# A change to a kernel

A Trainium2 kernel in raw Bass. Each change is traced through the code before it is run; then its result is given, and at the end why.

## The inputs

From the reference program:

~~~python
D_MODEL = 1024
BATCH = 1
SEQ = 256
DEPTH = 2
DEC_BATCH = 8
DEC_SEQ = 1
PAST_LEN = 2048
PAGE_SIZE = 128
D_MIX = D_MODEL
D_CONV = D_MIX // 2
D_LRU = D_MIX - D_CONV
N_LRU_HEADS = 8
LRU_HEAD_DIM = D_LRU // N_LRU_HEADS
SHORT_CONV_W = 3
LRU_CONV_W = 4
LRU_C = 8.0
D_IN = 3 * D_CONV + 2 * D_LRU
N_MEM = 256
N_MEM_HEADS = 4
MEM_HEAD_DIM = D_MODEL // N_MEM_HEADS
D_FF = 2816
N_EXPERTS = 8
TOP_K = 2
D_FF_EXPERT = 1408
N_DENSE = (DEPTH + 1) // 2
N_MOE = DEPTH // 2
EPS = 1e-6
kernel_name = 'hybrid_shortconv_rglru_xattn_moe_step'
~~~

The reference program's inputs, by name, type and shape:

~~~text
x_prompt: float32 [1, 256, 1024]
x_sample: float32 [8, 1, 1024]
state_shortconv: float32 [2, 8, 2, 512]
state_lru_conv: float32 [2, 8, 3, 512]
state_lru_h: float32 [2, 8, 512]
cache_mem_k: float32 [2, 8, 256, 4, 256]
cache_mem_v: float32 [2, 8, 256, 4, 256]
mem_prompt: float32 [1, 256, 1024]
norm_mix: float32 [2, 1024]
w_in: float32 [2, 1024, 2560]
w_short_conv: float32 [2, 3, 512]
w_lru_conv: float32 [2, 4, 512]
b_lru_conv: float32 [2, 512]
w_lru_a: float32 [2, 8, 64, 64]
b_lru_a: float32 [2, 512]
w_lru_x: float32 [2, 8, 64, 64]
b_lru_x: float32 [2, 512]
lru_lambda: float32 [2, 512]
norm_conv_out: float32 [2, 512]
norm_lru_out: float32 [2, 512]
w_mix_out: float32 [2, 1024, 1024]
norm_xattn: float32 [2, 1024]
norm_mem: float32 [2, 1024]
w_q: float32 [2, 1024, 1024]
w_k: float32 [2, 1024, 1024]
w_v: float32 [2, 1024, 1024]
w_o: float32 [2, 1024, 1024]
norm_ffn: float32 [2, 1024]
w_ff_gate: float32 [1, 1024, 2816]
w_ff_up: float32 [1, 1024, 2816]
w_ff_down: float32 [1, 2816, 1024]
w_router: float32 [1, 1024, 8]
w_moe_gate: float32 [1, 8, 1024, 1408]
w_moe_up: float32 [1, 8, 1024, 1408]
w_moe_down: float32 [1, 8, 1408, 1024]
norm_final: float32 [1024]
~~~

## The kernel

This version passes the check below. Parts that the changes do not touch are left out, as marked.

~~~python
import concourse.bass as bass
from concourse import mybir
from contextlib import ExitStack
import numpy as np
D = 1024
KT = D // 128
SEQ, DEC = 256, 8
T = SEQ + DEC
DEPTH = 2
G = 4
NZ = 20
MEM = 256
MT = MEM // 128
HEADS, HT = 4, 2
FF, FFT = 2816, 22
E, FE = 8, 1408
# ... lines 17 to 19 left out
RAWS = 4
CW = 3072
DNW = 2816
DW = 2048
DQ = 256
# ... lines 25 to 31 stand in the diff
IN_AT, V_AT, K_AT, MIX_AT, Q_AT, O_AT = (0, 61), (10, 71), (14, 75), (18, 78), (22, 82), (26, 86)
K_NEXT, GU0, DOWN0, DOWN_END, MOE0 = 30, 31, 53, 61, 90
def places(l):
    return IN_AT[l], V_AT[l], K_AT[l], MIX_AT[l], Q_AT[l], O_AT[l]
def expert_parts():
# ... lines 37 to 45 left out
    for e in range(2):
        for b in range(2):
            at = 0
            for n in (3, 3, 3, 2):
                out.append((12 + 2 * e + b, at, n, 512))
# ... lines 51 to 57 stand in the diff
def halves(k):
    if k >= MOE0:
        c = 2 * ((k - MOE0) % PAIR_CHUNKS)
        w0, w1 = (n * w for _, _, n, w in PARTS[c:c + 2])
# ... lines 62 to 71 stand in the diff
PK = {}
_at = 0
# ... lines 74 to 79 left out
def build(nc, x_in, mem_in, pk_in, dense_in, gu_in, down_in, moe_in, lru_in, router_in, cache_in,
# ... lines 81 to 83 left out
    ALU, ACT, AX = mybir.AluOpType, mybir.ActivationFunctionType, mybir.AxisListType
    ctx = ExitStack()
    with ctx:
        def sb(name, shape, dt=f32):
            return ctx.enter_context(nc.sbuf_tensor(name, shape, dt))
        def sem(name):
# ... lines 90 to 96 stand in the diff
        pk = sb("pk", [128, DEPTH, NPK])
        ones = sb("ones", [128, 128])
        ident = sb("ident", [128, 128])
        epsb = sb("epsb", [128, 1])
# ... lines 101 to 104 left out
        rt = sb("rt", [128, T])
# ... lines 106 to 111 left out
        def at(name, offset, shape, dt=f32):
            size = int(np.prod(shape[1:])) * (2 if dt == bf16 else 4)
            assert offset + size <= AREA * 4, name
            return nc.alloc_sbuf_tensor_at(name, shape, dt, offset=base + offset)
# ... lines 116 to 119 left out
        spare = at("spare", 0, [128, 2, DW])
# ... lines 121 to 126 left out
        sq = at("sq", 40960, [128, KT, T])
# ... lines 128 to 130 left out
        hf = at("hf", 71040, [128, KT, T])
        qt = at("qt", 40960, [128, KT, T])
        sq_d = at("sq_d", 71040, [128, KT, T])
        xq = at("xq", 61696, [128, 2, KT, T], f32r)
        qm = at("qm", 49408, [128, KT, DEC, 32])
# ... lines 136 to 139 left out
        o_s = at("o_s", 75008, [128, D])
# ... lines 141 to 157 left out
        sgm = [at(f"sgm{i}", o, [128, 512]) for i, o in enumerate((22240, 77120))]
# ... lines 159 to 164 stand in the diff
        lt = at("lt", 34592, [128, 3, E])
# ... lines 166 to 185 left out
        gs = at("gs", 80544, [128, 2])
# ... lines 187 to 192 stand in the diff
        s_par, s_lruw, s_small, s_kv, s_y, s_rw = (sem(n) for n in (
            "params_in", "lru_w_in", "small_out", "kv_out", "y_out", "router_in"))
        x_h, x_l, m_h, m_l, rm_done, rc_mm, rc_cp, gate_s = (sem(n) for n in (
            "stage_in_hi", "stage_in_lo", "mem_hi", "mem_lo", "mem_rstd", "mem_rstd_col_mm", "mem_rstd_col",
            "gate_scaled"))
        consts, dve_c = sem("consts"), sem("dve_chain")
        n_sq, n_ss, n_rt, n_h, n_hi, n_lo = (sem(n) for n in (
            "norm_squares", "norm_sum", "norm_root", "norm_scaled", "norm_hi", "norm_lo"))
        xc_done, gates_mm, gates_act, gate_a, u_w, u_sq = (sem(n) for n in (
            "xc_done", "gates_mm", "gates_act", "lru_a_done", "lru_w_done", "lru_root"))
        gelu_done, sm_done, lruw_zero = sem("gelu_done"), sem("small_ready"), sem("lru_w_zero")
        sc_mm, sc_max, sc_exp, sc_nrm, pt_mm, pt_cp, ov_mm, at_hi, at_lo = (sem(n) for n in (
            "score_mm", "score_max", "score_exp", "probs_ready", "probs_t_mm", "probs_t_ready", "attn_mm",
            "attn_hi", "attn_lo"))
# ... lines 207 to 212 stand in the diff
        cache_used, zeros, cx_done = sem("cache_used"), sem("masks_zeroed"), sem("short_conv_input")
        silu_done, ff_h = sem("silu_done"), sem("ff_h_ready")
        tk_mm, tk_cp, wr_ready, lg_mm, lg_cp, lt_mm, rk_in, rk_mm, route = (sem(n) for n in (
            "tok_major_mm", "tok_major_copied", "router_split", "logits_mm", "logits_copied", "logits_t_mm",
            "rank_in", "rank_mm", "routed"))
        g_in, g_exp, sp_in, sp_exp, ya_done, gs_cp = (sem(n) for n in (
            "gate_diff", "gate_exp", "softplus_in", "softplus_exp", "ya_ready", "slot_gate_ready"))
        oh_ready, ga_mm, ga_hi, ga_lo, oht_mm, oht_cp = (sem(n) for n in (
            "onehot_ready", "gather_mm", "gather_hi", "gather_lo", "onehot_t_mm", "onehot_t_ready"))
        xs_cp, tok_ss, tok_rt, sel_id = (sem(n) for n in (
            "ffn_in_samples", "token_sums", "token_roots", "slot_select_ident"))
        moe_out = sem("moe_blocks_evicted")
        m_silu, hx_mm, hx_h, hx_l, y_h, scat_mm, scat_add = (sem(n) for n in (
            "moe_silu", "moe_ht_mm", "moe_ht_hi", "moe_ht_lo", "moe_y_hi", "scatter_mm",
            "scatter_added"))
        class Chain:
            def __init__(self, eng, s):
                self.eng, self.sem, self.n, self.off = eng, s, 0, 0
            def __call__(self, ins):
                ins.then_inc(self.sem, 1)
                self.n += 1
            def wait(self):
                self.eng.wait_ge(self.sem, self.n + self.off)
        SQUARED = ["mix0", "mem", "co0", "lo0", "xattn0", "ffn0", "mix1", "co1", "lo1", "xattn1", "ffn1", "fin"]
        NORMS = [name for name in SQUARED if name != "ffn1"]
        order = {name: i for i, name in enumerate(NORMS)}
# ... lines 239 to 246 stand in the diff
            return ps[:, 0:2, :].rearrange("p a (k c) -> p (a k) c", c=128)[:, :, 4 * g:4 * g + 100:33]
        block = ctx.enter_context(nc.Block())
        SPLITS = ["g0", "g1", "fin"]
# ... lines 250 to 259 left out
        def nh_of(name, k):
            return KT * SPLITS.index(name) + k
        def pair_of(name, k):
            return 4 * SPLITS.index(name) + k
        def sq_of(name, k):
            n = 0
            for q in SQUARED:
                if q == name:
                    return n + k
                n += 1 if q[:2] in ("co", "lo") else 4
        @block.sync
        def _(sp):
            def load(src, off, k, width):
                if k >= RAWS:
                    sp.wait_ge(lo_done, off * 2 + (2 * k - 6))
                sp.dma_start(raw[:, k % RAWS, 0:width], src).then_inc(raw_full[k % RAWS], 16)
            def looped(src, k0, count, width):
                full = count // RAWS
                with sp.Fori(0, full) as i:
                    for u in range(RAWS):
                        load(src(i * RAWS + u), i * RAWS, k0 + u, width)
# ... lines 281 to 288 stand in the diff
            load(dense_in[0], 0, 0, DW)
            for j in range(4):
                sp.dma_start(x[:, 2 * j:2 * j + 2], x_in[:, 2 * j:2 * j + 2]).then_inc(s_x[j], 16)
            load(dense_in[1], 0, 1, DW)
            load(dense_in[2], 0, 2, DW)
# ... lines 294 to 296 left out
            for l in range(DEPTH):
                IN, V, KX, MIX, Q, O = places(l)
                used = CACHES * l
                d0 = (0, K_NEXT + 1)[l]
                first = 0 if l else RAWS
                looped(lambda j: dense_in[j + (first + d0)], IN + first, O - IN - first, DW)
# ... lines 303 to 319 stand in the diff
                    load(dense_in[K_NEXT], 0, K_NEXT, DW)
                    looped(lambda j: gu_in[j], GU0, 22, DW)
# ... lines 322 to 327 left out
            sp.wait_ge(route, 1)
            rounds = sp.value_load(cnt_i[0:1, 0:1], min_val=1, max_val=3)
            with sp.Fori(0, rounds) as r:
                with sp.Fori(0, 3) as p:
                    for u in range(RAWS, RAWS + PAIR_CHUNKS):
# ... lines 333 to 342 stand in the diff
            def fold_step(name, buf, j):
                pool.wait_ge(n_sq, sq_of(name, j + 1))
                fold_chain(pool.tensor_tensor(buf[:, 2 * j], buf[:, 2 * j], buf[:, 2 * j + 1], ALU.add))
                fold_chain.wait()
                if j:
                    ins = pool.tensor_tensor(buf[:, 0], buf[:, 0], buf[:, 2 * j], ALU.add)
                    if j == 1:
                        fold_chain(ins)
                    else:
                        ins.then_inc(n_fold, 1)
# ... lines 353 to 367 left out
            for l in range(DEPTH):
                IN, V, KX, MIX, Q, O = places(l)
# ... lines 370 to 431 left out
        def _(act):
# ... lines 433 to 448 left out
            def load_table(function, c=0):
                act.activation(warm[:, c:c + 1], epsb[:], function)
            def square(dst, src):
                act.activation(dst, src, ACT.Square).then_inc(n_sq, 1)
# ... lines 453 to 459 stand in the diff
                    act.activation(dst[:, k:k + 2], src(k), ACT.Copy).then_inc(n_hi, 1)
            def stage_hi(name, dst, k):
                act.activation(dst[:, k], x[:, k], ACT.Copy, scale=stage_gain(name, k)).then_inc(x_h, 1)
            def mem_hi(l, ks):
                for k in ks:
                    c = PK["g_mem"] + k
                    act.activation(m_hi[:, k], memn[:, k], ACT.Copy, scale=pk[:, l, c:c + 1]).then_inc(m_h, 1)
            def x_square(k, j, buf):
                def body():
                    act.wait_ge(evac, k + 1)
                    square(buf[:, 2 * j:2 * j + 2], x[:, 2 * j:2 * j + 2])
                return body
            def attn_hi(l, h):
                act.wait_ge(ov_mm, HEADS * l + h + 1)
                act.activation(a_hi[:, HT * h:HT * h + 2, 0:SEQ], ps[:, 2 + h % 2, :].rearrange(
                    "p (a t) -> p a t", a=2), ACT.Copy).then_inc(at_hi, 1)
# ... lines 476 to 489 left out
            for l in range(DEPTH):
                IN, V, KX, MIX, Q, O = places(l)
                P = pk[:, l, :]
# ... lines 493 to 581 left out
                def exps(h):
                    act.wait_ge(sc_max, HEADS * l + h + 1)
                    for t in range(2):
                        act.activation(pr[h % 2][:, t], ps[:, 4 + h % 2, t * MEM:(t + 1) * MEM], ACT.Exp,
                                       bias=stat[:, 2 * h + t:2 * h + t + 1],
# ... lines 587 to 606 stand in the diff
                def ffn_in(j):
                    def body():
                        act.wait_ge(evac, O + j + 1)
# ... lines 610 to 678 left out
            rounds = act.value_load(cnt_i[0:1, 0:1], min_val=1, max_val=3)
            with act.Fori(0, rounds) as r:
                with act.Fori(0, 4) as p:
                    it = r * 4 + p
# ... lines 683 to 689 left out
                    def after(i):
                        act.wait_ge(pe_done, off * 2 + (2 * MOE0 + i + 1))
                    def part_hi(i):
                        hi(off, MOE0 + i // 2, i % 2)
                    def gate(n):
                        e, b = n // 6, n % 6 // 2
                        w = block_w(n)
                        act.wait_ge(moe_out, it * PAIR_BLOCKS + (n + 2))
                        if n == 0:
                            act.wait_ge(gs_cp, it + 1)
                        act.activation(sgm[(3 * e + b) % 2][:, 0:w], ps[:, n % 4, 0:w], ACT.Silu,
# ... lines 701 to 708 stand in the diff
                            if n < 12:
# ... lines 710 to 716 left out
                        if i in (37, 39, 41):
                            gather_hi(it + 1, ((i - 37) // 2,))
# ... lines 719 to 728 stand in the diff
            chain = Chain(dve, dve_c)
# ... lines 730 to 732 left out
            def lo(off, k, s):
                c, w = halves(k)[s]
                m = 2 * k + s
                dve.wait_ge(hi_done, off * 2 + (m + 1))
                dve.tensor_tensor(wlo[m % 4][:, 0:w], raw[:, k % RAWS, c:c + w], whi[m % 4][:, 0:w].bitcast(f32),
                                  ALU.subtract).then_inc(lo_done, 1)
# ... lines 739 to 813 left out
            for l in range(DEPTH):
                IN, V, KX, MIX, Q, O = places(l)
# ... lines 816 to 918 left out
                keys(l, K_OF[l][0], KX).then_inc(evac, 1)
# ... lines 920 to 922 left out
                for i, j in enumerate(K_OF[l][1:]):
                    step(0, KX + 1 + i, lambda: keys(l, j, KX + 1 + i))
                def add_x(k, j):
                    return dve.tensor_tensor(x[:, 2 * j:2 * j + 2], x[:, 2 * j:2 * j + 2], banks(k, T), ALU.add)
                for j in range(4):
                    step(0, MIX + j, lambda: add_x(MIX + j, j),
                         lambda: stage_lo(f"xattn{l}", xq[:, 0], xq[:, 1], (2 * j, 2 * j + 1)))
                root_reciprocal(f"xattn{l}")
                for j in range(4):
                    step(0, Q + j, lambda: dve.scalar_tensor_tensor(
                        out=qt[:, 2 * j:2 * j + 2], in0=banks(Q + j, T), scalar=1.0 / 16, in1=over_pair(rstd),
                        op0=ALU.mult, op1=ALU.mult), split=j < 2)
                dve.wait_ge(evac, O)
                dve.wait_ge(zeros, 2 * l + 1)
                for h in range(HEADS):
                    ins = dve.tensor_copy(
                        qm[:].rearrange("p j b c -> p j (b c)")[:, HT * h:HT * h + HT, 8 * h:8 * h + 232:33],
                        qt[:, HT * h:HT * h + HT, SEQ:T])
                    if h < HEADS - 1:
                        chain(ins)
                ins.then_inc(qm_ready, 1)
                def score_max(h):
                    dve.wait_ge(sc_mm, HEADS * l + h + 1)
                    chain(dve.tensor_reduce(stat[:, 8 + 2 * (h % 2):10 + 2 * (h % 2)],
                                            ps[:, 4 + h % 2, :].rearrange("p (t m) -> p t m", t=2), AX.X, ALU.max))
                    chain.wait()
                    dve.tensor_scalar(stat[:, 2 * h:2 * h + 2], stat[:, 8 + 2 * (h % 2):10 + 2 * (h % 2)], -1.0, None,
                                      ALU.mult).then_inc(sc_max, 1)
                def normalised(h):
                    dve.wait_ge(sc_exp, 2 * (HEADS * l + h) + 2)
                    chain(dve.reciprocal(stat[:, 24 + 2 * h:26 + 2 * h], stat[:, 16 + 2 * h:18 + 2 * h]))
                    chain.wait()
                    for t in range(2):
                        ins = dve.tensor_scalar(pr[h % 2][:, t], pr[h % 2][:, t], stat[:, 24 + 2 * h + t:25 + 2 * h + t],
                                                None, ALU.mult)
                    ins.then_inc(sc_nrm, 1)
                def turned(h):
                    dve.wait_ge(pt_mm, HEADS * l + h + 1)
                    dve.tensor_copy(ptr[h % 2][:], ps[:, 6 + h % 2, :].rearrange("p (m t) -> p m t", m=2))\
                       .then_inc(pt_cp, 1)
                def attn_lo(h):
                    dve.wait_ge(at_hi, 6 * l + h + 1)
                    dve.tensor_tensor(a_lo[:, HT * h:HT * h + 2, 0:SEQ],
                                      ps[:, 2 + h % 2, :].rearrange("p (a t) -> p a t", a=2),
# ... lines 967 to 988 stand in the diff
                    dve.tensor_copy(
# ... lines 990 to 1007 stand in the diff
                    if l:
# ... lines 1009 to 1014 left out
                    if l and j == 0:
# ... lines 1016 to 1019 left out
                        dve.tensor_tensor(wr_lo[:, :, 0:E], rw[:], wr_hi[:, :, 0:E].bitcast(f32),
                                          ALU.subtract).then_inc(wr_ready, 1)
                    if l and j == 1:
# ... lines 1023 to 1029 stand in the diff
                        dve.tensor_copy(sel[0:DEC, 2, 0:128], ident[0:DEC]).then_inc(sel_id, 1)
                if l == 0:
                    stage_lo("ffn0", a_hi, a_lo, range(KT))
                    step(0, K_NEXT, lambda: keys(1, 0, K_NEXT))
                    root_reciprocal("ffn0")
                    dve.wait_ge(s_kv, 32)
                    def gated(off, j, last=False):
                        k = GU0 + j
                        dve.wait_ge(pe_done, off * 2 + (2 * k + 1))
# ... lines 1039 to 1048 left out
                        ins = dve.tensor_tensor(h_lo[:, off + j, :], hff[k % 2][:], h_hi[:, off + j, :].bitcast(f32),
# ... lines 1050 to 1059 left out
                    def down_out(j):
                        k = DOWN0 + j
                        chain(dve.tensor_tensor(dsc[:], ps[:, 2 * (k % 2), 0:T], rstd[:], ALU.mult))
                        chain.wait()
# ... lines 1064 to 1070 stand in the diff
            dve.wait_ge(lt_mm, 1)
            chain.wait()
            for i, w in enumerate((128, 128, 2 * DEC)):
                chain(dve.tensor_copy(lt[0:w, i], ps[0:w, 1, i * E:(i + 1) * E]))
# ... lines 1075 to 1157 left out
            with dve.Fori(0, rounds) as r:
                with dve.Fori(0, 4) as p:
# ... lines 1160 to 1169 left out
                    def slot_values():
                        dve.wait_ge(oht_mm, it + 1)
                        for u in range(2):
# ... lines 1173 to 1175 left out
                            ins = dve.tensor_reduce(rs[:, u:u + 1], got[:, :, 128 + 2 * E:SEL], AX.XY, ALU.add)
# ... lines 1177 to 1181 left out
                    def scattered(f0, f1):
                        for f in range(f0, f1):
                            dve.wait_ge(scat_mm, it * 8 + (f + 1))
                            dve.tensor_tensor(x[:, f], x[:, f], ps[:, 4 + f % 4, 0:T], ALU.add).then_inc(scat_add, 1)
                    def part_lo(i):
                        lo(off, MOE0 + i // 2, i % 2)
                    def hidden(n):
                        e, b = n // 6, n % 6 // 2
                        w = block_w(n)
                        dve.wait_ge(m_silu, it * 6 + (3 * e + b + 1))
                        dve.wait_ge(pe_done, off * 2 + (2 * MOE0 + BLOCK_END[n] + 1))
                        dve.scalar_tensor_tensor(out=hm[:, b * 512:b * 512 + w], in0=ps[:, n % 4, 0:w],
                                                 scalar=rs[:, e:e + 1], in1=sgm[(3 * e + b) % 2][:, 0:w], op0=ALU.mult,
# ... lines 1195 to 1205 stand in the diff
                        if BLOCK_END[n] == i and n < 12 and n % 2:
                            hidden(n)
                            if n == 1:
                                one_hots(it + 1)
# ... lines 1210 to 1215 left out
                        if i in (37, 39, 41):
                            gather_lo(it + 1, ((i - 37) // 2,))
                        if i == 47:
                            gather_lo(it + 1, (3,))
                        part_lo(i + 4)
                        if i == 45:
                            scattered(0, 4)
                    scattered(4, 8)
            root_reciprocal("fin")
            for k in range(KT):
                dve.scalar_tensor_tensor(out=hf[:, k], in0=x[:, k], scalar=col(0, "g_fin", k), in1=rstd[:],
                                         op0=ALU.mult, op1=ALU.mult).then_inc(n_h, 1)
        @block.tensor
        def _(pe):
# ... lines 1230 to 1233 left out
            def chunk(off, k, body):
                if not isinstance(off, int) or k >= 2:
                    pe.wait_ge(evac, off + (k - 1))
                for s in range(2):
                    pe.wait_ge(lo_done, off * 2 + (2 * k + s + 1))
                    body(k, s).then_inc(pe_done, 1)
# ... lines 1240 to 1260 left out
            def first_chunk(k, ready, m_h, m_l, w, beside=None):
                pe.wait_ge(lo_done, 2 * k + 2)
                if k >= 2:
                    pe.wait_ge(evac, k - 1)
                for p in range(4):
                    if beside and p == 3:
                        beside()
                    ready(p)
                    for s in range(2):
                        for i in (2 * p, 2 * p + 1):
                            last = slab(k, s, i, m_h, m_l, w)
                        if p == 3:
                            last.then_inc(pe_done, 1)
# ... lines 1274 to 1282 left out
            def down(k, s):
                h = (2 * k + s) % 4
                for i in range(11 * s, 11 * s + 11):
                    if k == DOWN0 and i == FFT - 2:
                        pe.wait_ge(ff_h, 1)
                    c = (i - 11 * s) * 128
# ... lines 1289 to 1302 stand in the diff
                pe.matmul(ps[:, 4, 0:w], ones[:], src[:, 0], start=True, stop=False)
                pe.wait_ge(n_sq, sq_of(name, 4))
                pe.matmul(ps[:, 4, 0:w], ones[:], src[:, 6], start=False, stop=False)
                pe.matmul(ps[:, 4, 0:w], ones[:], src[:, 7], start=False, stop=True).then_inc(n_ss, 1)
            def group_sum(name, src):
                pe.wait_ge(n_fold, FOLDED.index(name) + 1)
                pe.wait_ge(n_rt, order[name])
                pe.matmul(ps[:, 4, 0:T], ones[:], src[:, 0], start=True, stop=True).then_inc(n_ss, 1)
# ... lines 1311 to 1336 left out
            for l in range(DEPTH):
                IN, V, KX, MIX, Q, O = places(l)
# ... lines 1339 to 1391 left out
                def scores(h):
                    for t in range(2):
                        for d in range(HT):
                            last = pe.matmul(ps[:, 4 + h % 2, t * MEM:(t + 1) * MEM],
                                             qt[:, HT * h + d, t * 128:t * 128 + 128],
# ... lines 1397 to 1415 stand in the diff
                                last.then_inc(cache_used, 1)
                def probs_t(h):
                    pe.wait_ge(sc_nrm, HEADS * l + h + 1)
                    for m in range(MT):
                        for t in range(2):
                            last = pe.transpose(ps[:, 6 + h % 2, m * SEQ + t * 128:m * SEQ + t * 128 + 128],
                                                pr[h % 2][:, t, m * 128:m * 128 + 128], ident[:])
                    last.then_inc(pt_mm, 1)
                def outputs(h):
                    pe.wait_ge(pt_cp, HEADS * l + h + 1)
                    if h >= 2:
                        pe.wait_ge(at_lo, 6 * l + h - 1)
                    for d in range(HT):
                        for m in range(MT):
                            last = pe.matmul(ps[:, 2 + h % 2, d * SEQ:(d + 1) * SEQ],
                                             vt[:, m, h * 256 + d * 128:h * 256 + d * 128 + 128], ptr[h % 2][:, m],
# ... lines 1432 to 1448 stand in the diff
                scores(0)
# ... lines 1450 to 1483 stand in the diff
                        logits(j - 1)
                        token_major(j - 1)
                if l == 0:
                    pe.wait_ge(m_l, 2 * KT)
                    chunk(0, K_NEXT, proj(m_hi, m_lo, MEM, lambda: folded_sum("ffn0", sq)))
# ... lines 1489 to 1530 left out
            rounds = pe.value_load(cnt_i[0:1, 0:1], min_val=1, max_val=3)
            with pe.Fori(0, rounds) as r:
                with pe.Fori(0, 4) as p:
                    it = r * 4 + p
# ... lines 1535 to 1541 stand in the diff
                                last = pe.matmul(ps[:, 6 + u, i * SEL:i * SEL + SEL], oh[:, i, 128 * u:128 * u + 128],
                                                 sel[:, i], start=i == 0, stop=i == 2, skip_group_check=True)
                        last.then_inc(oht_mm, 1)
                    def expert_part(i):
                        n, k0, count, w = PARTS[i]
                        h = i % 4
                        if k0 == 0:
                            pe.wait_ge(moe_out, it * PAIR_BLOCKS + (n + 1))
# ... lines 1550 to 1565 left out
                    def turn(e):
                        if e:
                            pe.wait_ge(hx_l, it * 6 + 3)
                        else:
                            pe.wait_ge(gs_cp, it + 1)
                            pe.wait_ge(oht_cp, it * 2 + 2)
                        pe.wait_ge(moe_out, it * PAIR_BLOCKS + (6 * e + 10))
                        for b in range(3):
# ... lines 1574 to 1576 left out
                                                    ident[:])
# ... lines 1578 to 1587 stand in the diff
                                    last = pe.matmul(ps[:, 4 + f % 4, 0:T], y_part(y, e, f // 2)[:, w], oht[:, e],
                                                     start=e == 0 and part == 0, stop=e == 1 and part == 1)
                            last.then_inc(scat_mm, 1)
                    for i in range(2 * PAIR_CHUNKS):
# ... lines 1592 to 1598 left out
                        if i in (37, 39, 41):
                            if i == 37:
                                pe.wait_ge(hx_l, it * 6 + 6)
                            gather(it + 1, ((i - 37) // 2,))
# ... lines 1603 to 1614 stand in the diff
    a = {k: np.asarray(v) for k, v in inputs.items()}
# ... lines 1616 to 1651 left out
        at = 0
# ... lines 1653 to 1662 left out
    ins = dict(x_in=x_in, mem_in=mem_in, pk_in=np.stack(packs, axis=1), dense_in=np.concatenate(layers), gu_in=gu,
               down_in=down, moe_in=moe, lru_in=lru, router_in=router, cache_in=np.concatenate([kc, vc], axis=1))
# ... lines 1665 to 1667 left out
    ins = {f"{k}_dram": c(v) for k, v in ins.items()}
# ... lines 1669 to 1682 left out
~~~

## The check

Each version is built for the chip and then run in the instruction-level simulator with its race detector on. The run must end, and the outputs must be finite and agree with the reference within bounds. A version can fail by a data race, a semaphore race, a deadlock, NaN or inf, wrong values, a read of memory that it has not written, or a refusal by the build. The simulator fills memory that was never written with NaN and refuses most reads of bytes that still belong to an earlier tile. The race detector takes semaphore waits and drains, with what follows from them, as order. Queue order serves between TensorE's matmuls and transposes, except in the row-tile case below; on another engine it does not order a compute instruction's write after an earlier compute instruction's read, whatever the distance. It also counts as data races, when nothing orders them, two engines on one PSUM bank and 32-partition quadrant, reads included; two matmuls from different row tiles of one tiling mode into one bank and quadrant; and two Pool instructions in which different Q7 cores both read or both write the same 16 partitions, the cores being counted from each operand's start partition. A wait on an engine's compute instruction covers its earlier compute instructions. Most reads of SBUF or PSUM bytes last written under another tensor's name are refused, padding included.

## Change 1, to the kernel above

~~~diff
--- before.py
+++ after.py
@@ -25,7 +25,6 @@
 TT = ((0, 128), (128, 128), (256, 8))
 PAIR_CHUNKS = 24
 CACHES = 16
-RING_CACHES = 12
 HW = 1536
 SEL = 128 + 2 * 8 + 2
 K_OF = ((0, 1, 2, 3), (1, 2, 3))
@@ -51,7 +50,7 @@
                 at += n
     return out
 PARTS = expert_parts()
-PAIR_BLOCKS = 16
+PAIR_BLOCKS = 17
 BLOCK_END = {n: i for i, (n, _, _, _) in enumerate(PARTS)}
 def moe_width(c):
     return sum(n * w for _, _, n, w in PARTS[2 * c:2 * c + 2])
@@ -62,10 +61,12 @@
         return (0, w0), (w0, w1)
     w = (DNW if DOWN0 <= k < DOWN_END else DW) // 2
     return (0, w), (w, w)
+def ring_slot(c):
+    return c if c < 4 else c - 4 if c < 6 else c - 12
+def ring_caches(i):
+    return 1 if i % RAWS < 2 else 2
 def fills(k):
-    return (k + RING_CACHES * sum(k >= O_AT[l] for l in range(DEPTH))) // RAWS + 1
-def cache_place(l, c):
-    return O_AT[l] + RING_CACHES * l + (c - 2 if c < 8 else c - 4)
+    return k // RAWS + 1 + sum(ring_caches(k - O_AT[l]) for l in range(DEPTH) if k >= O_AT[l])
 ZL, ZC, ZX, ZG, ZB = 0, 4, 8, 12, 16
 _w = dict(g_mix=8, g_x=8, g_mem=8, g_ffn=8, g_fin=8, w_sc=12, w_lc=16, b_lc=4, b_a=4, b_x=4, lam=4,
           g_co=4, g_lo=4, st_sc=64, st_lc=96, st_h=32)
@@ -90,7 +91,11 @@
             return ctx.enter_context(nc.semaphore(name))
         raw = sb("raw", [128, RAWS, CW])
         whi = [sb(f"whi{i}", [128, HW], f32r) for i in range(4)]
+        whi_at = nc.sbuf_base - 16 * HW
         wlo = [sb(f"wlo{i}", [128, HW], f32r) for i in range(4)]
+        wlo_at = nc.sbuf_base - 16 * HW
+        wcache = [nc.alloc_sbuf_tensor_at(f"wcache{i}{j}", [128, DW], f32, offset=o + 4 * DW * i)
+                  for i in range(3) for j, o in enumerate((whi_at, wlo_at))]
         x = sb("x", [128, KT, T])
         a_hi = sb("a_hi", [128, KT, T], f32r)
         a_lo = sb("a_lo", [128, KT, T], f32r)
@@ -159,6 +164,7 @@
         hm = at("hm", 48960, [128, FE])
         hx_hi, hx_lo = ([at(f"{nm}{e}", 54592 + 5632 * (2 * e + part), [128, FET, 128], f32r) for e in range(2)]
                         for part, nm in enumerate(("hx_hi", "hx_lo")))
+        sq_f = at("sq_f", 54592, [128, KT, T])
         lg = at("lg", 36448, [128, T + DEC])
         rw = at("rw", 33824, [128, KT, E])
         iot_i = at("iot_i", 34080, [128, 128], i32)
@@ -187,6 +193,7 @@
         ps = ctx.enter_context(nc.psum_tensor("ps", [128, 8, 512], f32))
         raw_full = [sem(f"raw_full{i}") for i in range(RAWS)]
         spare_full = [sem(f"spare_full{i}") for i in range(2)]
+        w_full = [sem(f"cache_in_w{i}") for i in range(6)]
         hi_done, lo_done, pe_done, evac = sem("hi_done"), sem("lo_done"), sem("pe_done"), sem("evac")
         s_mem = [sem(f"mem_in{i}") for i in range(2)]
         s_x = [sem(f"x_in{i}") for i in range(4)]
@@ -207,6 +214,7 @@
         qm_ready, ss_max, ss_exp, ss_nrm, st_mm, st_cp, so_cp, sot_mm = (sem(n) for n in (
             "qm_ready", "s_score_max", "s_score_exp", "s_probs_ready", "s_probs_t_mm", "s_probs_t_ready",
             "s_attn_copied", "s_attn_t_mm"))
+        so_half = sem("s_attn_first_heads")
         comb_ready, sp_ready = sem("combine_weights"), sem("softplus_ready")
         n_fold, pool_c, iu_done, sc_done = (sem(n) for n in (
             "norm_squares_folded", "pool_chain", "lru_gated_input", "short_conv_done"))
@@ -239,8 +247,8 @@
         FOLDED = ["mix0", "mem", "co0", "lo0", "xattn0", "ffn0", "mix1", "co1", "lo1", "xattn1", "ffn1"]
         def y_part(buf, e, q):
             return buf[:, 4 * e + q, 0:DQ]
-        def y_block(buf, e, b):
-            return buf[:, 4 * e + 2 * b:4 * e + 2 * b + 2, 0:DQ]
+        def y_block(buf, e, b, q):
+            return buf[:, 4 * e + 2 * b + q[0]:4 * e + 2 * b + q[1], 0:DQ]
         def block_w(n):
             return 384 if n in (4, 5, 10, 11) else 512
         def sample_out(g):
@@ -281,8 +289,10 @@
                 for j in range(full * RAWS, count):
                     load(src(j), 0, k0 + j, width)
             def cache(l, c):
-                k = cache_place(l, c) % RAWS
+                k = (O_AT[l] + ring_slot(c)) % RAWS
                 sp.dma_start(raw[:, k, 0:DW], cache_in[l, c]).then_inc(raw_full[k], 16)
+            def cache_in_w(l, c):
+                sp.dma_start(wcache[c - 6][:], cache_in[l, c]).then_inc(w_full[c - 6], 16)
             def mem_half(j):
                 sp.dma_start(memn[:, 4 * j:4 * j + 4], mem_in[:, 4 * j:4 * j + 4]).then_inc(s_mem[j], 16)
             sp.dma_start(pk[:], pk_in).then_inc(s_par, 16)
@@ -303,17 +313,22 @@
                 sp.wait_ge(pe_done, 2 * MIX)
                 for c in range(2):
                     sp.dma_start(spare[:, c], cache_in[l, c]).then_inc(spare_full[c], 16)
-                for i in range(4):
+                for i, c in enumerate((4, 5, 2, 3)):
                     sp.wait_ge(lo_done, 2 * (Q + i) + 2)
-                    cache(l, 2 + i)
+                    cache(l, c)
+                sp.wait_ge(pe_done, 2 * O - 2)
+                for c in (6, 7):
+                    cache_in_w(l, c)
+                sp.wait_ge(pe_done, 2 * O)
+                for c in range(8, 12):
+                    cache_in_w(l, c)
+                sp.wait_ge(cache_used, used + 4)
                 for c in range(2):
-                    sp.wait_ge(cache_used, used + c + 1)
-                    sp.dma_start(spare[:, c], cache_in[l, 8 + c]).then_inc(spare_full[c], 16)
-                for c, held in ((6, 2), (7, 3), (10, 4), (11, 5), (12, 6), (13, 7), (14, 10), (15, 11)):
-                    sp.wait_ge(cache_used, used + held + 1)
+                    sp.dma_start(spare[:, c], cache_in[l, 12 + c]).then_inc(spare_full[c], 16)
+                for c in (14, 15):
                     cache(l, c)
                 for i in range(4):
-                    sp.wait_ge(cache_used, used + 13 + i)
+                    sp.wait_ge(cache_used, used + (8 if i < 2 else 16))
                     k = (O + i) % RAWS
                     sp.dma_start(raw[:, k, 0:DW], dense_in[O - IN + d0 + i]).then_inc(raw_full[k], 16)
                 if l == 0:
@@ -333,10 +348,10 @@
                         load_moe(p * PAIR_CHUNKS + u, r * 96 + p * 24, u)
                 for u in range(72 + RAWS, 96 + RAWS):
                     load_moe(u % 96, r * 96, u)
-            for j in range(2):
-                sp.wait_ge(n_h, nh_of("fin", 4 * j + 4))
-                sp.dma_start(y_out[:, 4 * j:4 * j + 4], hf[:, 4 * j:4 * j + 4]).then_inc(s_y, 16)
-            sp.wait_ge(s_y, 32)
+            for j in range(4):
+                sp.wait_ge(n_h, nh_of("fin", 2 * j + 2))
+                sp.dma_start(y_out[:, 2 * j:2 * j + 2], hf[:, 2 * j:2 * j + 2]).then_inc(s_y, 16)
+            sp.wait_ge(s_y, 64)
         @block.gpsimd
         def _(pool):
             fold_chain = Chain(pool, pool_c)
@@ -453,7 +468,7 @@
             def root(name, scale):
                 w = MEM if name == "mem" else T
                 act.wait_ge(n_ss, order[name] + 1)
-                act.activation(rt[:, 0:w], ps[:, 4, 0:w], ACT.Sqrt, bias=epsb[:, 0:1], scale=scale).then_inc(n_rt, 1)
+                act.activation(rt[:, 0:w], ps[:, 0 if name == "fin" else 4, 0:w], ACT.Sqrt, bias=epsb[:, 0:1], scale=scale).then_inc(n_rt, 1)
             def norm_hi(name, src, dst, ks=range(0, KT, 2)):
                 for k in ks:
                     act.wait_ge(n_h, nh_of(name, k + 2))
@@ -587,20 +602,21 @@
                                        accum_out=stat[:, 16 + 2 * h + t:17 + 2 * h + t]).then_inc(sc_exp, 1)
                 exps(0)
                 exps(1)
+                exps(2)
                 attn_hi(l, 0)
-                exps(2)
-                attn_hi(l, 1)
-                exps(3)
                 act.wait_ge(ss_max, l + 1)
                 act.activation(ps_s[:], ps[:, 0, 0:MEM], ACT.Exp, bias=stat[:, 32:33],
                                accum_out=stat[:, 34:35]).then_inc(ss_exp, 1)
-                attn_hi(l, 2)
+                exps(3)
+                attn_hi(l, 1)
+                act.wait_ge(cache_used, CACHES * l + 12)
                 hi(0, O, 0)
                 hi(0, O, 1)
-                attn_hi(l, 3)
+                attn_hi(l, 2)
                 act.wait_ge(sot_mm, 2 * l + 2)
                 for g in range(2):
                     act.activation(a_hi[:, :, SEQ + 4 * g:SEQ + 4 * g + 4], sample_out(g), ACT.Copy).then_inc(at_hi, 1)
+                attn_hi(l, 3)
                 load_table(ACT.Sqrt)
                 hi(0, O + 1, 0)
                 hi(0, O + 1, 1)
@@ -701,8 +717,9 @@
                                        scale=rs[:, e:e + 1]).then_inc(m_silu, 1)
                     def scaled_hi(n):
                         e, b = divmod(n - 12, 2)
-                        act.activation(y_block(a_hi, e, b), ps[:, n % 4, :].rearrange("p (q c) -> p q c", c=DQ), ACT.Copy,
-                                       scale=gs[:, e:e + 1]).then_inc(y_h, 1)
+                        for q in ((0, 2),) if n < 15 else ((0, 1), (1, 2)):
+                            act.activation(y_block(a_hi, e, b, q), ps[:, n % 4, q[0] * DQ:q[1] * DQ].rearrange(
+                                "p (q c) -> p q c", c=DQ), ACT.Copy, scale=gs[:, e:e + 1]).then_inc(y_h, 1)
                     for i, (n, _, _, _) in enumerate(PARTS):
                         if BLOCK_END[n] == i and (n >= 12 or n % 2 == 0):
                             after(i)
@@ -719,10 +736,13 @@
                         if i == 47:
                             gather_hi(it + 1, (3,))
                         part_hi(i + 4)
+            for j in range(2):
+                act.wait_ge(scat_add, rounds * 32 + (2 * j + 2))
+                square(sq_f[:, 2 * j:2 * j + 2], x[:, 2 * j:2 * j + 2])
             load_table(ACT.Sqrt)
-            act.wait_ge(scat_add, rounds * 32 + 1)
-            for j in range(4):
-                square(sq[:, 2 * j:2 * j + 2], x[:, 2 * j:2 * j + 2])
+            for k in range(4, KT):
+                act.wait_ge(scat_add, rounds * 32 + (k + 1))
+                square(sq_f[:, k], x[:, k])
             root("fin", 1.0 / D)
         @block.vector
         def _(dve):
@@ -967,22 +987,22 @@
                                       a_hi[:, HT * h:HT * h + 2, 0:SEQ].bitcast(f32), ALU.subtract).then_inc(at_lo, 1)
                 score_max(0)
                 score_max(1)
-                for h in range(2):
-                    normalised(h)
-                    turned(h)
-                    score_max(h + 2)
-                    attn_lo(h)
+                normalised(0)
+                normalised(1)
+                turned(0)
+                score_max(2)
+                attn_lo(0)
                 normalised(2)
                 dve.wait_ge(cache_used, CACHES * l + 8)
                 chain(dve.tensor_reduce(stat[:, 33:34], ps[:, 0, 0:MEM], AX.X, ALU.max))
                 chain.wait()
                 dve.tensor_scalar(stat[:, 32:33], stat[:, 33:34], -1.0, None, ALU.mult).then_inc(ss_max, 1)
-                turned(2)
-                normalised(3)
+                turned(1)
                 dve.wait_ge(ss_exp, l + 1)
                 chain(dve.reciprocal(stat[:, 35:36], stat[:, 34:35]))
                 chain.wait()
                 dve.tensor_scalar(ps_s[:], ps_s[:], stat[:, 35:36], None, ALU.mult).then_inc(ss_nrm, 1)
+                score_max(3)
                 dve.wait_ge(zeros, 2 * l + 2)
                 dve.wait_ge(st_mm, l + 1)
                 for r in range(4):
@@ -990,18 +1010,25 @@
                         ptm[:].rearrange("p m h b c -> p (m h) (b c)")[:, :, 33 * r:33 * r + 133:132],
                         ps[:, 1, 0:MEM].rearrange("p (m c) -> p m c", m=MT)[:, :, 33 * r:33 * r + 29:4]
                         .rearrange("p m (h q) -> p m h q", q=2)).then_inc(st_cp, 1)
+                normalised(3)
+                attn_lo(1)
+                turned(2)
+                turned(3)
+                for s in range(2):
+                    lo(0, O, s)
+                dve.wait_ge(so_half, 4 * l + 4)
+                dve.tensor_copy(o_s[:, 0:512], ps[:, 0, :]).then_inc(so_cp, 1)
+                dve.wait_ge(cache_used, CACHES * l + 16)
+                dve.tensor_copy(o_s[:, 512:1024], ps[:, 1, :]).then_inc(so_cp, 1)
                 attn_lo(2)
-                turned(3)
-                dve.wait_ge(cache_used, CACHES * l + 16)
-                dve.tensor_copy(o_s[:].rearrange("p (b d) -> p b d", b=2), ps[:, 0:2, :]).then_inc(so_cp, 1)
-                lo(0, O, 0)
-                attn_lo(3)
-                dve.wait_ge(at_hi, 6 * l + 6)
+                dve.wait_ge(at_hi, 6 * l + 5)
                 for g in range(2):
                     c = SEQ + 4 * g
                     dve.tensor_tensor(a_lo[:, :, c:c + 4], sample_out(g), a_hi[:, :, c:c + 4].bitcast(f32),
                                       ALU.subtract).then_inc(at_lo, 1)
-                lo(0, O, 1)
+                dve.wait_ge(at_hi, 6 * l + 6)
+                dve.tensor_tensor(a_lo[:, 6:8, 0:SEQ], ps[:, 3, :].rearrange("p (a t) -> p a t", a=2),
+                                  a_hi[:, 6:8, 0:SEQ].bitcast(f32), ALU.subtract).then_inc(at_lo, 1)
                 for s in range(2):
                     lo(0, O + 1, s)
                 for j in range(4):
@@ -1023,7 +1050,7 @@
                         dve.wait_ge(consts, 15)
                         chain(dve.tensor_copy(iot[:], iot_i[:]))
                         chain(dve.memset(gt[:], 0.0))
-                        dve.memset(lt[:], 0.0).then_inc(scat_add, 1)
+                        dve.memset(lt[:], 0.0).then_inc(scat_add, 8)
                         dve.memset(gs[:], 0.0).then_inc(moe_out, 4)
                         for t in range(2):
                             chain(dve.tensor_copy(sel[:, t, 0:128], ident[:]))
@@ -1064,7 +1091,7 @@
                         return dve.tensor_tensor(x[:, j, :], x[:, j, :], dsc[:], ALU.add)
                     for j in range(8):
                         step(0, DOWN0 + j, lambda: down_out(j), lambda: stage_lo("mix1", a_hi, a_lo, (j,)))
-            dve.wait_ge(scat_add, 1)
+            dve.wait_ge(scat_add, 8)
             dve.wait_ge(lg_mm, 1)
             chain(dve.tensor_copy(lg[0:E, 0:T], ps[0:E, 7, 0:T]))
             dve.tensor_copy(lg[0:E, T:T + DEC], ps[0:E, 7, SEQ:T]).then_inc(lg_cp, 1)
@@ -1195,11 +1222,13 @@
                                                  op1=ALU.mult).then_inc(moe_out, 2)
                     def scaled_lo(n):
                         e, b = divmod(n - 12, 2)
-                        dve.wait_ge(y_h, it * 4 + (n - 11))
-                        dve.scalar_tensor_tensor(out=y_block(a_lo, e, b),
-                                                 in0=ps[:, n % 4, :].rearrange("p (q c) -> p q c", c=DQ),
-                                                 scalar=gs[:, e:e + 1], in1=y_block(a_hi, e, b).bitcast(f32),
-                                                 op0=ALU.mult, op1=ALU.subtract).then_inc(moe_out, 1)
+                        for q in ((0, 2),) if n < 15 else ((0, 1), (1, 2)):
+                            dve.wait_ge(y_h, it * 5 + (n - 11 + q[0]))
+                            dve.scalar_tensor_tensor(out=y_block(a_lo, e, b, q),
+                                                     in0=ps[:, n % 4, q[0] * DQ:q[1] * DQ].rearrange(
+                                                         "p (q c) -> p q c", c=DQ),
+                                                     scalar=gs[:, e:e + 1], in1=y_block(a_hi, e, b, q).bitcast(f32),
+                                                     op0=ALU.mult, op1=ALU.subtract).then_inc(moe_out, 1)
                     for i, (n, _, _, _) in enumerate(PARTS):
                         if i == 0:
                             slot_values()
@@ -1289,14 +1318,6 @@
                     last = mm3(ps[:, 2 * (k % 2), 0:T], whi[h][:, c:c + 128], wlo[h][:, c:c + 128],
                                h_hi[:, i, :], h_lo[:, i, :], i == 0, i == FFT - 1)
                 return last
-            def sum_pair(name, src, j, pairs=4, w=T):
-                pe.wait_ge(n_sq, sq_of(name, j + 1))
-                if j == 0 and order[name]:
-                    pe.wait_ge(n_rt, order[name])
-                for i in (2 * j, 2 * j + 1):
-                    last = pe.matmul(ps[:, 4, 0:w], ones[:], src[:, i, 0:w], start=i == 0, stop=i == 2 * pairs - 1)
-                if j == pairs - 1:
-                    last.then_inc(n_ss, 1)
             def folded_sum(name, src, w=T):
                 pe.wait_ge(n_fold, FOLDED.index(name) + 1)
                 pe.wait_ge(n_rt, order[name])
@@ -1397,19 +1418,21 @@
                                              kt[:, HT * h + d, :], start=d == 0, stop=d == HT - 1)
                     last.then_inc(sc_mm, 1)
                 def cached(c):
-                    if c % 8 < 2:
-                        pe.wait_ge(spare_full[c % 8], 16 * (2 * l + c // 8 + 1))
-                        return spare[:, c % 8]
-                    n = cache_place(l, c)
-                    pe.wait_ge(raw_full[n % RAWS], 16 * (n // RAWS + 1))
-                    return raw[:, n % RAWS]
+                    if c in (0, 1, 12, 13):
+                        pe.wait_ge(spare_full[c % 4], 16 * (2 * l + c // 12 + 1))
+                        return spare[:, c % 4]
+                    if 6 <= c < 12:
+                        pe.wait_ge(w_full[c - 6], 16 * (l + 1))
+                        return wcache[c - 6]
+                    i = ring_slot(c)
+                    pe.wait_ge(raw_full[(O + i) % RAWS], 16 * (fills(O + i) - (ring_caches(i) if c < 6 else 1)))
+                    return raw[:, (O + i) % RAWS]
                 def sample_scores(b0):
-                    keys = [cached(b0), cached(b0 + 1)]
+                    keys = [cached(b0 + u) for u in range(4)]
                     for j in range(KT):
-                        for u in range(2):
+                        for u in range(4):
                             b = b0 + u
-                            g = 32 * (b % 4)
-                            last = pe.matmul(ps[g:g + 32, 0, 0:MEM], qm[:, j, b, :],
+                            last = pe.matmul(ps[32 * u:32 * u + 32, 0, 0:MEM], qm[:, j, b, :],
                                              keys[u][:, j * MEM:(j + 1) * MEM],
                                              start=b < 4 and j == 0, stop=b >= 4 and j == KT - 1)
                             if j == KT - 1:
@@ -1432,17 +1455,19 @@
                                              start=m == 0, stop=m == MT - 1)
                     last.then_inc(ov_mm, 1)
                 def sample_outputs(b0):
-                    vals = [cached(DEC + b0), cached(DEC + b0 + 1)]
+                    vals = [cached(DEC + b0 + u) for u in range(4)]
                     for h in range(HEADS):
                         for m in range(MT):
-                            for u in range(2):
+                            for u in range(4):
                                 b = b0 + u
-                                g = 32 * (b % 4)
+                                g = 32 * u
                                 o = m * D + h * 256
                                 last = pe.matmul(ps[g:g + 32, h // 2, (h % 2) * 256:(h % 2) * 256 + 256],
                                                  ptm[:, m, h, b, :], vals[u][:, o:o + 256],
                                                  start=b < 4 and m == 0 and h % 2 == 0, stop=b >= 4 and m == MT - 1,
                                                  skip_group_check=True)
+                                if b0 and h == 1 and m == MT - 1:
+                                    last.then_inc(so_half, 1)
                                 if h == HEADS - 1 and m == MT - 1:
                                     last.then_inc(cache_used, 1)
                 pe.wait_ge(evac, O)
@@ -1450,34 +1475,32 @@
                 scores(1)
                 pe.wait_ge(qm_ready, l + 1)
                 sample_scores(0)
-                sample_scores(2)
                 probs_t(0)
                 scores(2)
                 outputs(0)
                 sample_scores(4)
                 probs_t(1)
                 scores(3)
-                outputs(1)
-                sample_scores(6)
-                probs_t(2)
-                outputs(2)
-                probs_t(3)
                 pe.wait_ge(ss_nrm, l + 1)
                 for m in range(MT):
                     last = pe.transpose(ps[:, 1, m * 128:m * 128 + 128], ps_s[:, m * 128:m * 128 + 128], ident[:])
                 last.then_inc(st_mm, 1)
+                outputs(1)
+                probs_t(2)
                 pe.wait_ge(st_cp, 4 * l + 4)
-                for b0 in range(0, DEC, 2):
-                    sample_outputs(b0)
-                outputs(3)
-                pe.wait_ge(so_cp, l + 1)
+                sample_outputs(0)
+                probs_t(3)
+                sample_outputs(4)
+                outputs(2)
                 for j in range(KT):
+                    if j % 4 == 0:
+                        pe.wait_ge(so_cp, 2 * l + j // 4 + 1)
                     last = pe.transpose(ps[:, j // 4, (j % 4) * 128:(j % 4) * 128 + 128],
                                         o_s[:, j * 128:j * 128 + 128], ident[:])
                     if j % 4 == 3:
                         last.then_inc(sot_mm, 1)
-                pe.wait_ge(at_lo, 6 * l + 6)
-                chunk(0, O, by_a)
+                outputs(3)
+                first_chunk(O, lambda p: pe.wait_ge(at_lo, 6 * l + (5 if p < 3 else 6)), a_hi, a_lo, T)
                 for j in range(1, 4):
                     chunk(0, O + j, by_a)
                     if l:
@@ -1535,7 +1558,7 @@
                     off = r * 96 + p * 24
                     def slots():
                         pe.wait_ge(comb_ready, 1)
-                        pe.wait_ge(scat_add, it * 8 + 1)
+                        pe.wait_ge(scat_add, it * 8 + 8)
                         pe.wait_ge(ga_lo, it * 4 + 4)
                         for u in range(2):
                             for i in range(3):
@@ -1578,10 +1601,12 @@
                             last.then_inc(hx_mm, 1)
                     def scatter(f0, f1):
                         for f in range(f0, f1):
-                            if f % 4 == 0:
-                                pe.wait_ge(moe_out, it * PAIR_BLOCKS + (19 + f // 4))
+                            if f in (0, 4, 6):
+                                pe.wait_ge(moe_out, it * PAIR_BLOCKS + (19 + f // 4 + f // 6))
                             if f >= 4:
-                                pe.wait_ge(scat_add, it * 8 + (f - 2))
+                                pe.wait_ge(scat_add, it * 8 + (f + 5))
+                            if f == 7:
+                                pe.wait_ge(ga_lo, it * 4 + 8)
                             w = slice((f % 2) * 128, (f % 2) * 128 + 128)
                             for e in range(2):
                                 for part, y in enumerate((a_hi, a_lo)):
@@ -1603,12 +1628,14 @@
                         if i == 45:
                             pe.wait_ge(ga_lo, it * 4 + 7)
                             scatter(0, 4)
-                    pe.wait_ge(scat_add, it * 8 + 5)
+                    pe.wait_ge(scat_add, it * 8 + 12)
                     gather(it + 1, (3,))
-                    pe.wait_ge(ga_lo, it * 4 + 8)
                     scatter(4, 8)
-            for j in range(4):
-                sum_pair("fin", sq, j)
+            pe.wait_ge(n_rt, order["fin"])
+            for k in range(KT):
+                pe.wait_ge(n_sq, sq_of("fin", k // 2 + 1 if k < 4 else k - 1))
+                last = pe.matmul(ps[:, 0, 0:T], ones[:], sq_f[:, k], start=k == 0, stop=k == KT - 1)
+            last.then_inc(n_ss, 1)
 def kernel(**inputs):
     import concourse.bacc as bacc
     from concourse.bass_utils import run_bass_kernel_spmd as run
~~~

### Trace

1. The diff, in its order.
 - Constants: `RING_CACHES` goes, `PAIR_BLOCKS` becomes 17, and `fills`, `ring_slot` and `ring_caches` set the `raw` counts.
 - `wcache[0..5]` overlays `whi`/`wlo`; new `sq_f` at 54592; new semaphores `w_full`, `so_half`.
 - `y_block` takes a range `q`.
 - SP: new cache order, `y_out` in four stores.
 - ACT: fin root reads bank 0, attention reordered, `scaled_hi` split for n = 15, fin squares into `sq_f`.
 - DVE: attention reordered, `so_cp` twice per layer, `scat_add` base 8, `scaled_lo` split.
 - PE: four samples per group, `first_chunk` for O, `scatter` and `slots` waits, fin sum in bank 0.

2. Overlay size. Four `whi` tiles are 4 * 1536 * 4 = 24576 bytes = `16 * HW`; three f32 tiles of 8192 bytes fill that. `wcache[0]`/`[1]` cover tiles 0 and part of 1. They load after `pe_done` 2*O-2. O is 26 or 86, so chunk O-1 uses m = 2O-2, 2O-1, slots 2 and 3. Slots 0 and 1 are free. The other four wait for 2*O. The names read by PE are the names the DMA writes, behind `w_full` 16*(l+1).

3. When do `whi` tiles get overwritten again? `act.wait_ge(cache_used, CACHES * l + 12)` precedes `hi(0, O, 0)`. Scores give 8 increments and `sample_outputs(0)` gives 4, so caches 6 to 11 are read. `lo` follows through `hi_done`. Closed.

4. Ring counts. O%4 = 2. Slot O holds cache 4, then chunk O; slot O+2 holds 2, then 14, then chunk O+2. `fills(O)` minus 1 is cache 4's fill; `fills(O+2)` minus 2 is cache 2's and minus 1 is 14's. Caches 14, 15 load after `cache_used` 4, chunk O after 8, chunk O+2 after 16. Each follows the last reader of its slot.

5. Does the attention order stall?
 - DVE `score_max(2)` needs `scores(2)`, which needs `sc_nrm` 1 from `normalised(0)`. ACT `exps(2)` then frees `attn_hi(0)`, behind `outputs(0)` and `turned(0)`.
 - `ss_max` needs `cache_used` 8, which PE reaches before waiting on `ss_nrm`. `score_max(3)` needs `scores(3)`, also issued before that wait.
 - `turned(3)` needs `probs_t(3)`, after `sample_outputs(0)`, whose `st_cp` precedes it on DVE. `hi(0, O, 0)` needs `cache_used` 12 and chunk O, which SP issues after 8.
 No cycle appears.

6. Banks in attention. The reuse of `pr`, `ptr` and `stat` goes through `sc_nrm` and PE order: `exps(2)` rewrites `pr[0]` after `scores(2)`, behind `probs_t(0)`. `so_half` gets four increments at h = 1, m = 1, after which only bank 1 is written, so DVE's bank 0 copy is apart. PE transposes into bank 0 after `so_cp` 2l+1 while DVE copies bank 1, and into bank 1 after 2l+2. `at_hi` runs 3, 5, 6 and `at_lo` likewise. `first_chunk` waits for 5, which covers a_hi/a_lo 0..5 and both sample reads, then 6. The slab body is left out.

7. Four samples in one bank write quadrants 0, 32, 64 and 96. The Trainium skill's PSUM page gives `first_mm` clearing per bank and written quadrant, so the start at b < 4 clears only its own quadrant; b >= 4 adds onto it. Sound.

8. `scat_add`: base 8, eight per pass. `slots` waits it*8+8, the end of the preceding pass. Scatter f = 4 reuses the bank of f = 0 and waits it*8+9 = 8+8it+1; f = 7 waits it*8+12. The final squares wait rounds*32+2 and so on; before the last pass the count is 8+(4*rounds-1)*8 = 32*rounds, so +2 means f = 0, 1 added. Exact.

9. `sq_f` covers 54592..63040, over `hx_hi0` and `hx_lo0`. Their last PE reads precede the last pass's scatter matmuls, which precede the `scat_add` waited on. The fin `n_sq` count is two pairs then four singles: k = 4 waits `sq_of`+3, k = 7 waits +6. Good.

10. `moe_out`: base 4, 12 from hidden, then 1+1+1+2, so 17. After n = 12, 13, 14, 15a, 15b the count stands at it*17 + 17, 18, 19, 20, 21. Scatter f = 0 waits 19 (q 0, 1 of both experts), f = 4 waits 20, f = 6 waits 21. `expert_part` n = 3 of the next pass waits it*17+4, exactly all of the old pass. `turn` waits 10 and 16, the hidden counts. Consistent.

11. `y_h`: 5 per pass. n = 12, 13, 14 give 1, 2, 3; n = 15 gives 4 for q = (0, 1) and 5 for (1, 2). DVE waits `it * 5 + (n - 11 + q[0])`: 4 for the first half, 5 for the second. The data dependence on `a_hi` is right. Is the bank free of ACT at that point?

12. Bank n%4 for n = 15 is bank 3, for both halves. ACT issues the read of `ps[:, 3, 0:256]` with the increment to 4, then the read of `ps[:, 3, 256:512]` with the increment to 5. DVE passes at 4 and reads `ps[:, 3, 0:256]`. Nothing makes ACT's second read wait for DVE, and DVE's first read does not wait for 5. Both cover all 128 partitions. Different columns do not help: the Trainium skill's PSUM page says that ScalarE and VectorE reads of one bank and quadrant collide even at disjoint columns. The old code waited for ACT's whole read before DVE read that bank.

13. Could an unseen line order them? The ACT pair sits in one Python loop inside `scaled_hi`, with nothing between its two activations. The DVE wait is printed immediately before its instruction. So the pair is unordered in every pass, starting with it = 0.

14. Fin bank 0: PE writes it after `n_rt`, and the last expert readers of bank 0 finished before `moe_out` 21 was met by scatter. The root read follows `n_ss`. This closes.

15. Weighing: the overlay, ring, attention and count changes close on the printed lines. The split of n = 15 leaves an ACT read and a DVE read of PSUM bank 3 unordered. That is a bank conflict on any schedule as the detector counts it, and it is met in the first expert pass. The forecast is a data race.

Verdict before the run: it fails with a data race (chance of passing: 4 in 100).

### Result

The version failed with a data race.

~~~text
PsumBankConflict: PSUM bank conflict (core 0): DVE READ(ps) and the earlier Activation READ(ps) both use PSUM bank 3, partitions 0-31, and nothing orders them: the earlier instruction is Activation instruction #500 and engine DVE is only synchronized with Activation instructions through #499.
Prior Instruction I-2118 : ACT Activation out=[dt.float32r@a_hi_set+1848:[[2112, 128], [1, 256]]] in=[dt.float32@ps_set+1792:[[4096, 128], [1, 256]], 0, dt.float32@gs_136_set+1:[[2, 128], [1, 1]], 0] func=ActivationFunctionType.Copy  update:S[moe_y_hi]++1
Current Instruction I-3829 : DVE TensorScalarPtr wait:S[moe_y_hi]>=R[DVE_tmp_3826] out=[dt.float32r@a_lo_set+1584:[[2112, 128], [1, 256]]] in=[dt.float32@ps_set+1536:[[4096, 128], [1, 256]], dt.float32@gs_136_set+1:[[2, 128], [1, 1]], dt.float32@a_hi_set+1584:[[2112, 128], [1, 256]]] op0=AluOpType.mult reverse0=False op1=AluOpType.subtract reverse1=False apply_transpose=False is_tensor_scalar_addr=False is_scalar_tensor_tensor=True is_tensor_tensor_scan=False negate_second_output=False  update:S[moe_blocks_evicted]++1
~~~

## Trying a fix

Step 12 found this fault: Activation #500 is the second n = 15 read (`ps_set+1792`), while DVE, synchronized only through #499, reads `ps_set+1536`, also bank 3. Both halves in `scaled_lo` must wait for the fifth `y_h` increment of the pass.

~~~diff
--- before.py
+++ after.py
@@ -1224,5 +1224,5 @@
                         e, b = divmod(n - 12, 2)
                         for q in ((0, 2),) if n < 15 else ((0, 1), (1, 2)):
-                            dve.wait_ge(y_h, it * 5 + (n - 11 + q[0]))
+                            dve.wait_ge(y_h, it * 5 + (n - 11 + n // 15))
                             dve.scalar_tensor_tensor(out=y_block(a_lo, e, b, q),
                                                      in0=ps[:, n % 4, q[0] * DQ:q[1] * DQ].rearrange(
~~~

The waits become 1, 2, 3 for n = 12 to 14 and 5 for both halves of n = 15, so both ACT reads of bank 3 end before DVE's first. ACT's second half waits for nothing new, so no cycle is added, and `moe_out` still gains 17 per pass. The final squares and the bank 0 sum recount correctly; the remaining risk is a later fault, likely in left-out lines, that the early stop hid. Chance of passing: 88 in 100.

The patched version passed the check.

The run confirms that the wait for 5 on both halves removes the conflict and that no later fault stops the check; the patched version was not run on a chip. The split and its 17 counts stay. Given up is the overlap of DVE's first half with ACT's second half. Holding ACT's second half until `moe_out` reaches `it * PAIR_BLOCKS + 20` would be another place, untested.

## Why change 1 failed

The rule is the Trainium skill's PSUM page's: two engines on one bank and 32-partition quadrant need an order between them, even for reads. Before the change a single activation read the whole bank and raised `y_h` once, so the DVE wait covered it all. A chip is exposed too: that page measured ScalarE read with VectorE read raising `PSUM_COLLISION` and mostly giving wrong data when the streams overlap. This kernel's overlap on a chip was not run.

The trace in hindsight. Steps 11 and 12 decided it and hold: they set the threshold 4 against ACT's second read. Recounted: the `moe_out` base of 4 aside, 12 + 5 = 17 increments per pass, as `PAIR_BLOCKS` says; `sq_f` ends at 54592 + 8448 = 63040; `scat_add` before the last pass is 32 * rounds. Step 6 left the slab body open, and steps 9 and 14 lean on left-out lines: the PE reads of `hx_hi`/`hx_lo` and the gather's banks. Step 15 therefore says too much where it lets the overlay, ring, attention and count changes close on the printed lines. The patched version leaves the overlay, ring counts, four-sample groups and fin sum as change 1 wrote them, and the check accepts them together; no run tested one alone.

To carry over. When one engine's PSUM access is split so that another engine can start on the first half, check whether both halves lie in one bank and quadrant. If they do, the other engine's access and the second half still need an order, whichever goes first: a semaphore per half orders the data but not the bank.
